# A change to a kernel

A Trainium2 kernel in Tile for eight cores. Each change is traced through the code before it is run; then its result is given, and at the end why.

## The inputs

From the reference program:

~~~python
D_MODEL = 1024
BATCH = 1
SEQ = 512
DEPTH = 1
HEAD_DIM = 64
MOBA_HEADS = D_MODEL // (2 * HEAD_DIM)
DIFF_HEADS = D_MODEL // (4 * HEAD_DIM)
MOBA_WIDTH = MOBA_HEADS * HEAD_DIM
DIFF_QK_WIDTH = DIFF_HEADS * 2 * HEAD_DIM
DIFF_V_DIM = 2 * HEAD_DIM
DIFF_WIDTH = DIFF_HEADS * DIFF_V_DIM
MIX_WIDTH = MOBA_WIDTH + DIFF_WIDTH
IN_PROJ_WIDTH = 3 * MOBA_WIDTH + 2 * DIFF_QK_WIDTH + DIFF_WIDTH
MOBA_BLOCK = 256
MOBA_TOPK = 3
MOBA_QCHUNK = 32
DENSE_QBLOCK = 128
FFN_HIDDEN = ((8 * D_MODEL + 3 * 256 - 1) // (3 * 256)) * 256
ROPE_THETA = 10000.0
RMS_EPS = 1e-6
kernel_name = "hymba_moba_diffattn_swiglu"
_drawn_inputs = setup_float32
def setup_float32(seed: int = 0) -> dict:
    key = jax.random.key(0)
    ks = jax.random.split(key, 17)
    f32 = jnp.float32
    def nrm(k, shape, scale):
        return jax.random.normal(k, shape, f32) * scale
    def gain(k, shape):
        return 1.0 + 0.02 * jax.random.normal(k, shape, f32)
    L = DEPTH
    return {
        "x": jax.random.normal(ks[0], (BATCH, SEQ, D_MODEL), f32),
        "attn_norm": gain(ks[1], (L, D_MODEL)),
        "w_in": nrm(ks[2], (L, D_MODEL, IN_PROJ_WIDTH), D_MODEL ** -0.5),
        "moba_q_norm": gain(ks[3], (L, HEAD_DIM)),
        "moba_k_norm": gain(ks[4], (L, HEAD_DIM)),
        "diff_q_norm": gain(ks[5], (L, HEAD_DIM)),
        "diff_k_norm": gain(ks[6], (L, HEAD_DIM)),
        "lambda_q1": nrm(ks[7], (L, HEAD_DIM), 0.1),
        "lambda_k1": nrm(ks[8], (L, HEAD_DIM), 0.1),
        "lambda_q2": nrm(ks[9], (L, HEAD_DIM), 0.1),
        "lambda_k2": nrm(ks[10], (L, HEAD_DIM), 0.1),
        "diff_subln": gain(ks[11], (L, DIFF_V_DIM)),
        "w_out": nrm(ks[12], (L, MIX_WIDTH, D_MODEL), MIX_WIDTH ** -0.5),
        "ffn_norm": gain(ks[13], (L, D_MODEL)),
        "w_gate": nrm(ks[14], (L, D_MODEL, FFN_HIDDEN), D_MODEL ** -0.5),
        "w_up": nrm(ks[15], (L, D_MODEL, FFN_HIDDEN), D_MODEL ** -0.5),
        "w_down": nrm(ks[16], (L, FFN_HIDDEN, D_MODEL), FFN_HIDDEN ** -0.5),
    }
def setup_float32(seed=0):
    import zlib
    import numpy as np
    out = dict(_drawn_inputs(seed))
    spreads = {}
    factors = {'attn_norm': 2.757,
     'moba_q_norm': 8.0,
     'moba_k_norm': 8.0,
     'diff_q_norm': 4.857,
     'diff_k_norm': 4.754,
     'lambda_k1': 2.926,
     'lambda_q2': 7.528,
     'lambda_k2': 8.0,
     'diff_subln': 4.741,
     'ffn_norm': 4.152}
    for name, (base, spread) in spreads.items():
        noise = np.random.default_rng([zlib.crc32(name.encode()), seed]).standard_normal(out[name].shape)
        drawn = base * np.exp(spread * noise) if base else spread * noise
        out[name] = __import__('jax').numpy.asarray(drawn.astype(out[name].dtype))
    for name, factor in factors.items():
        out[name] = (out[name] * factor).astype(out[name].dtype)
    return out
def setup_inputs():
    return {k: jnp.asarray(v).astype(jnp.bfloat16) for k, v in setup_float32(0).items()}
~~~

## The kernel

This version passes the check below.

~~~python
import math
import ml_dtypes
import numpy as np
import concourse.bass as bass
from concourse import mybir
from concourse.kernels.custom_comms.operand import get_peer_info
from concourse.libnrt import ArmIdentity
BF = mybir.dt.bfloat16
F16 = mybir.dt.float16
F32 = mybir.dt.float32
ACT = mybir.ActivationFunctionType
ALU = mybir.AluOpType
AX = mybir.AxisListType
P = 128
EPS = 1e-6
GROUPS = [list(range(8))]
HALF = 1408
CHUNKS = [(0, 512), (512, 512), (1024, 384)]
ORDER = """
xp30:pe xp10:pe ssq0:act vaT:pe xp20:pe ga:dve xp00:pe xp21:pe xp11:pe xp31:pe xe02:dve ssqs:act xe01:act xp01:pe
xsT:pe xe00:act vqT:pe mse0:dve xe03:dve vsT:pe ssq1:act gs:dve projq0:pe gb:dve epsd0:pool projk0:pe cpq0:act xsE:dve
mse1:dve rot0q0:dve a2ax:pool epsd1:pool gotx:net sqq0:act sqk0:act pe1q0:pe pe1k0:pe lnq0:act rot1q0:dve cpk0:act
lnk0:act exq0:act ssqr:dve rot0k0:dve pe2q0:pe projk1:pe rot1k0:dve mse2:dve sqk1:act rs1:pool exk0:act mse3:dve
cpk1:act lam0:pool epsd2:pool epsd3:pool projq1:pe rs3:pool lam1:dve out1q0:dve cpq1:act pe2k0:pe pe1k1:pe sqq1:act
out0q0:dve rot1k1:dve rot0q1:dve outk0:dve v0:pe pe1q1:pe rot1q1:dve lam2:act S00:pe rot0k1:dve S10:pe rs0:pool
lnk1:act S11:pe M10:dve pe2k1:pe S01:pe exk1:act M11:dve outk1:dve lnq1:act pe2q1:pe ve0:act v1:pe exq1:act rs2:pool
M00:dve out1q1:dve E11:act out0q1:dve E00:act E10:act S12:pe lam3:pool S13:pe T11:pe M01:dve M12:dve S03:pe M13:dve
ve1:act M03:dve R11:dve E01:act E12:act v2:pe ve2:dve E13:act C11:dve T12:pe E03:act v3:pe T13:pe ve3:act T10:pe
R12:dve V11:pe C12:dve V12:pe C10:act R10:dve R03:dve C13:dve O11:dve S02:pe R13:dve V10:pe O12:act lam4:pool V13:pe
T00:pe D11:pool vbT:pe O10:act D12:pool M02:dve T01:pe T03:pe D10:dve R01:dve O13:act D13:dve E02:act T02:pe a2a1:pool
C01:dve C03:dve gf:dve C00:act V03:pe V00:pe R00:dve V01:pe C02:dve R02:dve O01:dve O03:dve zx0:pe D01:dve V02:pe
O00:act got1:net D03:pool D00:dve O02:act D02:dve cb1:dve a2a0:pool cb0:dve dsq2:dve dsq3:act got0:net zx1:pe dsq0:dve
dsq1:act warm:pe dmn:dve drs:act dn1:act dn3:dve dn0:dve mT:pe warm2:pe dn2:act dT:pe mE:dve opm1:pe opm0:pe dE:dve
opd0:pe silu:act hE0:dve opd1:pe g0a:pe sq20:act x2E0:dve sq21:act ss2:pe hE2:dve g0b:pe ssl:dve x2E1:dve swap:pool
"""
def input_shard_spec():
    return {
        "w_out": (None, None, "hbm"),
        "w_gate": (None, None, "hbm"),
        "w_up": (None, None, "hbm"),
        "w_down": (None, "hbm", None),
    }
def _tables():
    pos = np.arange(512, dtype=np.float64)
    inv = 1.0 / (10000.0 ** (np.arange(0, 64, 2) / 64.0))
    ang = inv[:, None] * pos[None, :]
    cos = np.tile(np.cos(ang), (4, 1))
    sin = np.tile(np.sin(ang), (4, 1))
    t16 = np.concatenate([cos[:, :256], sin[:, :256], cos[:, 256:], sin[:, 256:]], axis=1).astype(np.float16)
    perm = np.zeros((P, P))
    for b in range(2):
        for i in range(32):
            perm[b * 64 + 32 + i, b * 64 + i] = -1.0
            perm[b * 64 + i, b * 64 + 32 + i] = 1.0
    ones = np.ones((P, P))
    blk = np.zeros((P, P))
    blk[:64, :64] = 1.0 / 64
    blk[64:, 64:] = 1.0 / 64
    i = np.arange(P)
    mq = np.where(i[None, :] > i[:, None], -1e30, 0.0)
    tb = np.concatenate([ones, blk, perm, mq], axis=1).astype(ml_dtypes.bfloat16)
    sel = np.zeros((2, 2, P, P))
    for h in range(2):
        sel[h, h] = np.eye(P)
    sel = sel.transpose(2, 0, 1, 3).reshape(P, 4 * P).astype(ml_dtypes.bfloat16)
    return t16, tb, np.eye(P).astype(ml_dtypes.bfloat16), sel
class _Plan:
    def __init__(self):
        self.ops = {}
        self.then = {}
        self.insts = {}
    def add(self, name, eng, deps, fn, alloc=None, uses=()):
        self.ops[name] = dict(eng=eng if isinstance(eng, dict) else {eng[0]: eng[1]}, deps=list(deps), fn=fn,
                              alloc=alloc, uses=([alloc] if alloc else []) + list(uses))
    def arrive(self, name, t):
        self.ops[name] = dict(at=t, deps=[])
    def run(self, order):
        for item in order.split():
            name, eng = item.split(":")
            self.insts[name] = self.ops[name]["fn"](eng)
            for issue in self.then.get(name, ()):
                issue()
def _after(tc, inst, *deps):
    for d in deps:
        tc.add_manual_dep(
            inst.ins, d.ins.name,
            mybir.DependencyInfo(mybir.DependencyClass.Sync, mybir.DependencyReason.DATA), reason="order of loads")
def kernel(tc, ins, outs):
    nc = tc.nc
    with tc.manual_schedule():
        _body(tc, nc, ins, outs)
def _body(tc, nc, ins, outs):
    x = ins["x"][0]
    out = outs[0][0]
    t16_np, tb_np, id_np, sel_np = _tables()
    t16_d = nc.inline_tensor(t16_np, name="t16")
    tb_d = nc.inline_tensor(tb_np, name="tb")
    id_d = nc.inline_tensor(id_np, name="idt")
    sel_d = nc.inline_tensor(sel_np, name="sel")
    with (
        tc.sbuf_pool(name="wts", bufs=1) as wp,
        tc.sbuf_pool(name="acts", bufs=1) as ap_,
        tc.sbuf_pool(name="work", bufs=3) as wk,
        tc.psum_pool(name="ps", bufs=8) as pp,
    ):
        def bank(name, dt=F32):
            return pp.tile([P, 2048 // (4 if dt == F32 else 2)], dt, name=name, tag="bank")
        idt = wp.tile([P, P], BF, name="idt")
        ident = idt[:]
        xt = [ap_.tile([P, 1024], BF, name=f"x{t}") for t in range(2)]
        xs = ap_.tile([P, 256], BF, name="xs")
        nc.scalar.dma_start(out=idt[:], in_=id_d[:, :])
        nc.scalar.dma_start(out=xt[1][:], in_=x[P:2 * P, :])
        nc.scalar.preload_act_table_set("natural_log_exp_and_others")
        nc.sync.dma_start(out=xt[0][:], in_=x[0:P, :])
        va = wp.tile([8, P], BF, name="va")
        nc.gpsimd.dma_start(out=va[:], in_=ins["attn_norm"][0].rearrange("(k p) -> k p", p=P))
        dummy = wp.tile([P, 512], BF, name="dummy")
        nc.vector.memset(dummy[:], 0.0)
        pid = nc.sync.partition_id()
        off64 = nc.sync.snap(pid * 64)
        srow = nc.sync.snap((pid // 4) * 128 + 256)
        scol = nc.sync.snap((pid % 4) * 256)
        vs = wp.tile([2, P], BF, name="vs")
        apid = nc.scalar.partition_id()
        acol = nc.scalar.snap((apid % 4) * 256)
        nc.scalar.dma_start(out=vs[:], in_=ins["attn_norm"][0][bass.ds(acol, 256)].rearrange("(k p) -> k p", p=P))
        nc.sync.dma_start(out=xs[:], in_=x[bass.ds(srow, P), bass.ds(scol, 256)])
        w3 = ins["w_in"][0].rearrange("(k p) e -> p k e", p=P)
        wraw = wp.tile([P, 8, 448], BF, name="wraw")
        def load_w(dst, seg):
            return nc.sync.dma_start(out=wraw[:, :, dst:dst + 64], in_=w3[:, :, seg * 512:(seg + 1) * 512][:, :, bass.ds(off64, 64)])
        t16 = wp.tile([P, 2, 2, 256], F16, name="t16")
        tb = wp.tile([P, 4, P], BF, name="tb")
        for dst, seg in ((0, 0), (64, 3), (128, 1), (192, 4)):
            load_w(dst, seg)
        vq = wp.tile([2, P], BF, name="vq")
        nc.gpsimd.dma_start(out=vq[0:1, 0:64], in_=ins["moba_q_norm"][0:1, :])
        nc.gpsimd.dma_start(out=vq[0:1, 64:128], in_=ins["diff_q_norm"][0:1, :])
        nc.gpsimd.dma_start(out=vq[1:2, 0:64], in_=ins["moba_k_norm"][0:1, :])
        nc.gpsimd.dma_start(out=vq[1:2, 64:128], in_=ins["diff_k_norm"][0:1, :])
        nc.sync.dma_start(out=t16[:, 0], in_=t16_d[:, 0:512].rearrange("p (a b) -> p a b", a=2))
        nc.sync.dma_start(out=tb[:].rearrange("p a b -> p (a b)"), in_=tb_d[:, :])
        ones, blk, perm, mq = (tb[:, i, :] for i in range(4))
        vb = wp.tile([5, P], BF, name="vb")
        lv = wp.tile([P, 4, 64], BF, name="lv")
        nc.sync.dma_start(out=vb[4:5, :], in_=ins["diff_subln"][0:1, :])
        for i, nm in enumerate(("lambda_q1", "lambda_k1", "lambda_q2", "lambda_k2")):
            nc.sync.dma_start(out=lv[:, i, :], in_=ins[nm][0:1, :].broadcast_to([P, 64]))
        xr = ap_.tile([P, 512], BF, name="xr")
        sel = wp.tile([P, 2, P], BF, name="sel")
        wo = wp.tile([P, 8, 512], BF, name="wo")
        wo_d = ins["w_out"][0].rearrange("(k p) e -> p k e", p=P)
        wg = wp.tile([P, 8, HALF], BF, name="wg")
        wu = wp.tile([P, 8, HALF], BF, name="wu")
        wd = wp.tile([P, 11, 1024], BF, name="wd")
        wd_d = ins["w_down"][0].rearrange("(k p) e -> p k e", p=P)
        off128 = nc.sync.snap((pid // 2) * 128)
        mine = nc.sync.snap((pid % 2) * 512)
        other = nc.sync.snap(512 - (pid % 2) * 512)
        selo = nc.sync.snap((pid % 2) * 256)
        def late_loads(first):
            ld = load_w(256, 2)
            _after(tc, ld, *first)
            nc.sync.dma_start(out=wraw[:, :, 320:448], in_=w3[:, :, 2560:3072][:, :, bass.ds(off128, 128)])
            nc.sync.dma_start(out=t16[:, 1], in_=t16_d[:, 512:1024].rearrange("p (a b) -> p a b", a=2))
            nc.sync.dma_start(out=vb[0:4, :], in_=ins["ffn_norm"][0][bass.ds(mine, 512)].rearrange("(k p) -> k p", p=P))
            nc.sync.dma_start(out=xr[:], in_=x[bass.ds(off128, P), bass.ds(mine, 512)])
            nc.sync.dma_start(out=sel[:].rearrange("p a b -> p (a b)"), in_=sel_d[:, bass.ds(selo, 256)])
            for k in (4, 0):
                nc.sync.dma_start(out=wo[:, k:k + 4, :], in_=wo_d[:, k:k + 4, :])
            gu_load(0, 0, 0)
            gu_load(0, 0, 1)
            gu_load(1, 0, 0)
        def gu_load(c, half, i):
            lo, n = CHUNKS[c]
            src = ins[("w_gate", "w_up")[i]][0][bass.ds(other if half else mine, 512), lo:lo + n]
            return nc.sync.dma_start(out=(wg, wu)[i][:, 4 * half:4 * half + 4, lo:lo + n], in_=src.rearrange("(k p) e -> p k e", p=P))
        def wd_load(k0, k1, lo, n):
            return nc.sync.dma_start(out=wd[:, k0:k1, lo:lo + n], in_=wd_d[:, k0:k1, lo:lo + n])
        vt = ap_.tile([P, 4, 192], BF, name="vt")
        qz = [ap_.tile([P, 512], F16, name=f"qz{m}") for m in range(2)]
        nc.vector.memset(qz[0][64:128, :], 0.0)
        nc.vector.memset(qz[1][0:64, :], 0.0)
        mh = wp.tile([P, 4], F32, name="mh")
        nc.vector.memset(mh[:], -0.5)
        pw = bank("pw")
        for i in range(5):
            nc.tensor.matmul(pw[:], lhsT=dummy[:, 0:P], rhs=dummy[:], start=True, stop=True)
        PIECES = [(0, 256), (256, 256), (512, 256), (768, 128), (896, 128)]
        DIRECT = 3
        ya = [wo[:, :, 0:256], wo[:, :, 256:512], wraw[:, :, 0:256]]
        ya += [ap_.tile([P, 8, n], BF, name=f"ya{i}")[:] for i, (lo, n) in enumerate(PIECES) if i >= DIRECT]
        STORES = [(0, 2), (2, 3), (3, 5)]
        rx = ap_.tile([P, 8, 256], F16, name="rx")
        rq8 = ap_.tile([P, 8, 1], F32, name="rq8")
        rom = ap_.tile([P, 8, 64], BF, name="rom")
        rod = ap_.tile([P, 8, 128], BF, name="rod")
        hTr = ap_.tile([P, 4, P], BF, name="hTr")
        ssr = ap_.tile([P, 1], F32, name="ssr")
        arms = [ArmIdentity(k, n=128) for k in range(128)]
        place = {a.logical: a.pa for a in arms}
        opened = tc.collective(replica_groups=GROUPS, shared_outs=[rx[:], rq8[:], rom[:], rod[:], hTr[:], ssr[:]], sems=5)
        cc = opened.__enter__()
        plan = _Plan()
        add = plan.add
        B = {}
        for nm, t in (("x0", 2.85), ("x1", 3.8), ("xs", 4.0), ("vs", 4.9), ("wq", 5.4), ("wk", 6.9), ("t16a", 7.3), ("tb", 7.7), ("fifo", 6.7),
                      ("wv", 10.9), ("t16b", 11.4), ("va", 3.1), ("vq", 4.8), ("vb", 11.4), ("lv", 8.2), ("xr", 12.5)):
            plan.arrive(nm, t)
        def E(e):
            return nc.vector if e == "dve" else nc.gpsimd
        def scaled(e, dst, src, s):
            if e == "act":
                return nc.scalar.activation(dst, src, ACT.Copy, scale=s)
            return nc.vector.tensor_scalar(out=dst, in0=src, scalar1=s, scalar2=None, op0=ALU.mult)
        def take(name, dt=F32):
            B[name] = bank(name.split(".")[0], dt)
            return B[name]
        ga = wp.tile([P, 8], F32, name="ga")
        add("vaT", ("pe", 0.05), ["va"], lambda e: nc.tensor.transpose(take("pv", BF)[:, 0:8], va[:], ident[0:8, 0:8]), alloc="pv")
        add("ga", ("dve", 0.07), ["vaT"], lambda e: nc.vector.tensor_scalar(
            out=ga[:], in0=B["pv"][:, 0:8], scalar1=1.0 / 16, scalar2=None, op0=ALU.mult), uses=["pv"])
        gb = wp.tile([P, 2], F32, name="gb")
        def f_gb(e):
            nc.vector.tensor_scalar(out=gb[:, 0:1], in0=B["pgb"][:, 0:1], scalar1=0.125, scalar2=None, op0=ALU.mult)
            nc.vector.tensor_copy(gb[:, 1:2], B["pgb"][:, 1:2])
        add("vqT", ("pe", 0.05), ["vq"], lambda e: nc.tensor.transpose(take("pgb", BF)[:, 0:2], vq[:], ident[0:2, 0:2]), alloc="pgb")
        add("gb", ("dve", 0.14), ["vqT"], f_gb, uses=["pgb"])
        gf = wp.tile([P, 5], F32, name="gf")
        def f_gf(e):
            nc.vector.tensor_copy(gf[:, 0:4], B["pgf"][:, 0:4])
            nc.vector.tensor_scalar(out=gf[:, 4:5], in0=B["pgf"][:, 4:5], scalar1=0.8, scalar2=None, op0=ALU.mult)
        add("vbT", ("pe", 0.05), ["vb"], lambda e: nc.tensor.transpose(take("pgf", BF)[:, 0:5], vb[:], ident[0:5, 0:5]), alloc="pgf")
        add("gf", ("dve", 0.14), ["vbT"], f_gf, uses=["pgf"])
        gsub = gf[:, 4:5]
        xT = ap_.tile([P, 8, 256], F16, name="xT")
        xsend = ap_.tile([P, 256], F16, name="xsend")
        qsend = ap_.tile([P, 1], F32, name="qsend")
        ss = ap_.tile([P, 4], F32, name="ss")
        mse = ap_.tile([P, 4], F32, name="mse")
        rs = ap_.tile([P, 4], F32, name="rs")
        epsd = ap_.tile([P, 4, P], BF, name="epsd")
        def f_ssq(t):
            def f(e):
                sq = wk.tile([P, 1024], BF, name="sqx")
                if e == "act":
                    nc.scalar.activation(sq[:], xt[t][:], ACT.Square, accum_out=ss[:, t:t + 1])
                else:
                    nc.vector.scalar_tensor_tensor(out=sq[:], in0=xt[t][:], scalar=1.0, in1=xt[t][:], op0=ALU.mult, op1=ALU.mult, accum_out=ss[:, t:t + 1])
            return f
        def f_xp(h, j, t):
            def f(e):
                if t == 0:
                    take(f"pt.{h}{j}", BF)
                for i in range(2):
                    k = 2 * j + i
                    nc.tensor.transpose(
                        B[f"pt.{h}{j}"][:, i * 512 + t * P:i * 512 + (t + 1) * P], xt[2 * h + t][:, k * P:(k + 1) * P], ident)
            return f
        def f_xe(h, j):
            def f(e):
                for i in range(2):
                    k = 2 * j + i
                    scaled(e, xT[:, k, :], B[f"pt.{h}{j}"][:, i * 512:i * 512 + 256], ga[:, k:k + 1])
            return f
        def f_mse(t):
            return lambda e: nc.vector.tensor_scalar(
                out=mse[:, t:t + 1], in0=ss[:, t:t + 1], scalar1=1.0 / (1024 * 256), scalar2=EPS / 256, op0=ALU.mult, op1=ALU.add)
        def f_epsd(t):
            return lambda e: E(e).tensor_scalar(out=epsd[:, t, :], in0=ident, scalar1=mse[:, t:t + 1], scalar2=EPS, op0=ALU.mult, op1=ALU.mult)
        def f_rs(t):
            return lambda e: nc.gpsimd.tensor_tensor(out=rs[:, t:t + 1], in0=mse[:, t:t + 1], in1=mh[:, 0:1], op=ALU.pow)
        for t in range(2):
            add(f"ssq{t}", {"act": 1.04, "dve": 1.14}, [f"x{t}"], f_ssq(t))
        for t in range(4):
            add(f"mse{t}", ("dve", 0.07), [f"ssq{t}" if t < 2 else "ssqr"], f_mse(t))
            add(f"epsd{t}", ("pool", 0.34), [f"mse{t}"], f_epsd(t))
            add(f"rs{t}", ("pool", 0.5), [f"mse{t}"], f_rs(t))
        for j in range(4):
            b = f"pt.0{j}"
            add(f"xp{j}0", ("pe", 0.2), ["x0"], f_xp(0, j, 0), alloc=b)
            add(f"xp{j}1", ("pe", 0.2), ["x1", f"xp{j}0"], f_xp(0, j, 1), uses=[b])
            add(f"xe0{j}", {"dve": 0.52, "act": 0.72}, [f"xp{j}1", "ga"], f_xe(0, j), uses=[b])
        gs = wp.tile([P, 2], F32, name="gs")
        send = []
        def f_xsT(e):
            pt = take("ptx", BF)
            for i in range(2):
                nc.tensor.transpose(pt[:, i * P:(i + 1) * P], xs[:, i * P:(i + 1) * P], ident)
        def f_xsE(e):
            for i in range(2):
                send.append(scaled(e, xsend[:, i * P:(i + 1) * P], B["ptx"][:, i * P:(i + 1) * P], gs[:, i:i + 1]))
        def f_ssqs(e):
            sq = wk.tile([P, 256], BF, name="sqs", bufs=1)
            acc = qsend[:]
            if e == "act":
                i = nc.scalar.activation(sq[:], xs[:], ACT.Square, accum_out=acc)
            else:
                i = nc.vector.scalar_tensor_tensor(out=sq[:], in0=xs[:], scalar=1.0, in1=xs[:], op0=ALU.mult, op1=ALU.mult, accum_out=acc)
            send.append(i)
        def f_a2ax(e):
            inc = cc.remote_dma_broadcast_einops(rx[:], xsend[:], remote_sem=cc.sems[0], repeat="R p f -> S p R f")
            inc += cc.remote_dma_broadcast_einops(rq8[:], qsend[:], remote_sem=cc.sems[0], repeat="R p f -> S p R f")
            cc.wait_inc(cc.sems[0], inc, acquire=[rx[:], rq8[:]])
            late_loads(send)
        add("vsT", ("pe", 0.05), ["vs"], lambda e: nc.tensor.transpose(take("pvs", BF)[:, 0:2], vs[:], ident[0:2, 0:2]), alloc="pvs")
        add("gs", ("dve", 0.07), ["vsT"], lambda e: nc.vector.tensor_scalar(
            out=gs[:], in0=B["pvs"][:, 0:2], scalar1=1.0 / 16, scalar2=None, op0=ALU.mult), uses=["pvs"])
        add("xsT", ("pe", 0.2), ["xs"], f_xsT, alloc="ptx")
        add("xsE", {"dve": 0.4, "act": 0.5}, ["xsT", "gs"], f_xsE, uses=["ptx"])
        add("ssqs", {"dve": 0.34, "act": 0.4}, ["xs"], f_ssqs)
        add("a2ax", ("pool", 0.5), ["xsE", "ssqs"], f_a2ax)
        add("gotx", ("net", 2.35), ["a2ax", "fifo"], lambda e: None)
        add("ssqr", ("dve", 0.08), ["gotx"], lambda e: nc.vector.tensor_reduce(
            out=ss[:, 2:4], in_=rq8[:].rearrange("p (t j) o -> p t (j o)", t=2), axis=AX.X, op=ALU.add))
        XDEP = [[f"xe0{j}" for j in range(4)], ["gotx"]]
        def x_moving(h, k):
            if h == 0:
                return xT[:, k, :]
            return rx[:, k // 2:8:4, (k % 2) * P:(k % 2 + 1) * P]
        def x_rows(t, k):
            if t < 2:
                return xT[:, k, t * P:(t + 1) * P]
            return rx[:, 4 * (t - 2) + k // 2, (k % 2) * P:(k % 2 + 1) * P]
        kT = ap_.tile([P, 512], F16, name="kT")
        T = {}
        def f_proj(n, h):
            lo = {"q": 0, "k": 128}[n]
            def f(e):
                pq = take(f"pq.{n}{h}")
                for k in range(8):
                    nc.tensor.matmul(pq[:, 0:256] if h == 0 else pq[:, 0:256].rearrange("p (a b) -> p a b", a=2), lhsT=wraw[:, k, lo:lo + P], rhs=x_moving(h, k), start=(k == 0), stop=(k == 7))
            return f
        def f_cp(n, h):
            def f(e):
                T["g", n, h] = wk.tile([P, 256], F16, name="qg", bufs=4)
                g = gb[:, 0:1] if n == "q" else gb[:, 1:2]
                nc.scalar.activation(T["g", n, h][:], B[f"pq.{n}{h}"][:, 0:256], ACT.Copy, scale=g)
            return f
        def f_sq(n, h):
            def f(e):
                T["s", n, h] = wk.tile([P, 256], BF, name="sqq", bufs=4)
                nc.scalar.activation(T["s", n, h][:], B[f"pq.{n}{h}"][:, 0:256], ACT.Square)
            return f
        def f_rot(n, h, i):
            def f(e):
                T[i, n, h] = wk.tile([P, 256], F16, name=f"rot{i}", bufs=4)
                E(e).tensor_tensor(out=T[i, n, h][:], in0=T["g", n, h][:], in1=t16[:, h, i, :], op=ALU.mult)
            return f
        def f_pe1(n, h):
            def f(e):
                pm = take(f"pm.{n}{h}")
                nc.tensor.matmul(pm[:, 0:256], lhsT=ones, rhs=epsd[:, 2 * h:2 * h + 2, :].rearrange("p a b -> p (a b)"), start=True, stop=False)
                nc.tensor.matmul(pm[:, 0:256], lhsT=blk, rhs=T["s", n, h][:], start=False, stop=True)
            return f
        def f_pe2(n, h):
            def f(e):
                pr = take(f"pr.{n}{h}")
                nc.tensor.matmul(pr[:, 0:256], lhsT=ident, rhs=T[0, n, h][:], start=True, stop=False)
                nc.tensor.matmul(pr[:, 0:256], lhsT=perm, rhs=T[1, n, h][:], start=False, stop=True)
            return f
        def f_ln(n, h):
            def f(e):
                T["r", n, h] = wk.tile([P, 256], F32, name="rq", bufs=4)
                nc.scalar.activation(T["r", n, h][:], B[f"pm.{n}{h}"][:, 0:256], ACT.Ln)
            return f
        def f_ex(n, h):
            return lambda e: nc.scalar.activation(T["r", n, h][:], T["r", n, h][:], ACT.Exp, scale=-0.5)
        def f_out(n, h, p0, m, d):
            return lambda e: nc.vector.tensor_tensor(
                out=d[p0:p0 + m, h * 256:(h + 1) * 256], in0=B[f"pr.{n}{h}"][p0:p0 + m, 0:256], in1=T["r", n, h][p0:p0 + m, :], op=ALU.mult)
        for h in range(2):
            for n in "qk":
                b, c, d = f"pq.{n}{h}", f"pm.{n}{h}", f"pr.{n}{h}"
                add(f"proj{n}{h}", ("pe", 0.95 if h == 0 else 1.06), ["w" + n] + XDEP[h], f_proj(n, h), alloc=b)
                add(f"cp{n}{h}", ("act", 0.36), [f"proj{n}{h}", "gb"], f_cp(n, h), uses=[b])
                add(f"sq{n}{h}", ("act", 0.26), [f"proj{n}{h}"], f_sq(n, h), uses=[b])
                for i in range(2):
                    add(f"rot{i}{n}{h}", {"dve": 0.2, "pool": 0.63}, [f"cp{n}{h}", "t16a" if h == 0 else "t16b"], f_rot(n, h, i))
                add(f"pe1{n}{h}", ("pe", 0.27), [f"sq{n}{h}", f"epsd{2 * h}", f"epsd{2 * h + 1}", "tb"], f_pe1(n, h), alloc=c)
                add(f"pe2{n}{h}", ("pe", 0.27), [f"rot0{n}{h}", f"rot1{n}{h}", "tb"], f_pe2(n, h), alloc=d)
                add(f"ln{n}{h}", ("act", 0.26), [f"pe1{n}{h}"], f_ln(n, h), uses=[c])
                add(f"ex{n}{h}", ("act", 0.31), [f"ln{n}{h}"], f_ex(n, h))
                if n == "q":
                    add(f"out1q{h}", ("dve", 0.33), [f"ex{n}{h}", f"pe2{n}{h}"], f_out(n, h, 64, 64, qz[1]), uses=[d])
                    add(f"out0q{h}", ("dve", 0.33), [f"ex{n}{h}", f"pe2{n}{h}"], f_out(n, h, 0, 64, qz[0]), uses=[d])
                else:
                    add(f"outk{h}", ("dve", 0.33), [f"ex{n}{h}", f"pe2{n}{h}"], f_out(n, h, 0, P, kT), uses=[d])
        def f_v(t):
            def f(e):
                pv_ = take(f"pvv.{t}")
                for k in range(8):
                    nc.tensor.matmul(pv_[:, 0:192], lhsT=x_rows(t, k), rhs=wraw[:, k, 256:448], start=(k == 0), stop=(k == 7))
            return f
        def f_ve(t):
            def f(e):
                scaled(e, vt[:, t, :], B[f"pvv.{t}"][:, 0:192], rs[:, t:t + 1])
            return f
        for t in range(4):
            add(f"v{t}", ("pe", 0.8), ["wv"] + XDEP[t // 2], f_v(t), alloc=f"pvv.{t}")
            add(f"ve{t}", {"act": 0.3, "dve": 0.33}, [f"v{t}", f"rs{t}"], f_ve(t), uses=[f"pvv.{t}"])
        so = [ap_.tile([P, 8, 64], BF, name="som"), ap_.tile([P, 8, 128], BF, name="sod")]
        ro = [rom, rod]
        VT, DV = [vt[:, :, 0:64], vt[:, :, 64:192]], [64, 128]
        def f_S(m, t):
            def f(e):
                w = (t + 1) * P
                s = take(f"s.{m}{t}")
                nc.tensor.matmul(s[:, 0:w], lhsT=qz[m][:, t * P:w], rhs=kT[:, 0:w], start=True, stop=False)
                nc.tensor.matmul(s[:, t * P:w], lhsT=ident, rhs=mq, start=False, stop=True)
            return f
        def f_M(m, t):
            def f(e):
                w = (t + 1) * P
                T["nm", m, t] = wk.tile([P, 1], F32, name="nm", bufs=8)
                nc.vector.tensor_reduce(out=T["nm", m, t][:], in_=B[f"s.{m}{t}"][:, 0:w], axis=AX.X, op=ALU.max, negate=True)
            return f
        def f_E(m, t):
            def f(e):
                w = (t + 1) * P
                T["sm", m, t] = wk.tile([P, 1], F32, name="sm", bufs=8)
                T["p", m, t] = wk.tile([P, 512], BF, name="pb", bufs=8)
                return nc.scalar.activation(T["p", m, t][:, 0:w], B[f"s.{m}{t}"][:, 0:w], ACT.Exp, bias=T["nm", m, t][:], accum_out=T["sm", m, t][:])
            return f
        def f_T(m, t):
            def f(e):
                pt = take(f"ptp.{m}{t}", BF)
                for k in range(t + 1):
                    nc.tensor.transpose(pt[:, k * P:(k + 1) * P], T["p", m, t][:, k * P:(k + 1) * P], ident)
            return f
        def f_C(m, t):
            def f(e):
                w = (t + 1) * P
                T["pT", m, t] = wk.tile([P, 512], BF, name="pT", bufs=8)
                src = B[f"ptp.{m}{t}"][:, 0:w]
                if e == "act":
                    nc.scalar.copy(T["pT", m, t][:, 0:w], src)
                else:
                    nc.vector.tensor_copy(T["pT", m, t][:, 0:w], src)
            return f
        def f_R(m, t):
            def f(e):
                T["rc", m, t] = wk.tile([P, 1], F32, name="rc", bufs=8)
                nc.vector.reciprocal(T["rc", m, t][:], T["sm", m, t][:])
            return f
        def f_V(m, t):
            def f(e):
                po = take(f"po.{m}{t}")
                for k in range(t + 1):
                    nc.tensor.matmul(po[:, 0:DV[m]], lhsT=T["pT", m, t][:, k * P:(k + 1) * P], rhs=VT[m][:, k, :], start=(k == 0), stop=(k == t))
            return f
        def f_O(m, t):
            def f(e):
                return scaled(e, so[m][:, 2 * t, :], B[f"po.{m}{t}"][:, 0:DV[m]], T["rc", m, t][:])
            return f
        def f_D(m, t):
            def f(e):
                dst, src = so[m][:, 2 * t + 1, :], so[m][:, 2 * t, :]
                return nc.scalar.copy(dst, src) if e == "act" else E(e).tensor_copy(dst, src)
            return f
        for m in (1, 0):
            for t in range(4):
                w = (t + 1) * P
                n = f"{m}{t}"
                hs = range(t // 2 + 1)
                add("S" + n, ("pe", 0.066 + w / 1950), [f"out{m}q{t // 2}"] + [f"outk{h}" for h in hs], f_S(m, t), alloc="s." + n)
                add("M" + n, ("dve", 0.07 + w / 960), ["S" + n], f_M(m, t), uses=["s." + n])
                add("E" + n, ("act", 0.24 + w / 1200), ["M" + n], f_E(m, t), uses=["s." + n])
                add("T" + n, ("pe", 0.066 * (t + 1)), ["E" + n], f_T(m, t), alloc="ptp." + n)
                add("C" + n, {"dve": 0.07 + w / 1920, "act": 0.15 + w / 1200}, ["T" + n], f_C(m, t), uses=["ptp." + n])
                add("V" + n, ("pe", 0.066 * (t + 1)), ["C" + n] + [f"ve{k}" for k in range(t + 1)], f_V(m, t), alloc="po." + n)
                add("R" + n, ("dve", 0.08), ["E" + n], f_R(m, t))
                add("O" + n, {"act": 0.25 if m else 0.2, "dve": 0.26 if m else 0.2}, ["V" + n, "R" + n], f_O(m, t), uses=["po." + n])
                add("D" + n, {"pool": 0.3, "dve": 0.12, "act": 0.2}, ["O" + n], f_D(m, t))
        def paced(at, gates, *loads):
            def issue():
                for i, load in enumerate(loads):
                    ld = load()
                    if not i:
                        _after(tc, ld, *[plan.insts[g] for g in gates])
            plan.then.setdefault(at, []).append(issue)
        def gul(*a):
            return lambda: gu_load(*a)
        paced("a2a1", [f"{w}1{t}" for t in range(4) for w in "OD"], gul(1, 0, 1))
        paced("a2a0", [f"{w}0{t}" for t in range(4) for w in "OD"], gul(0, 1, 0), gul(0, 1, 1), gul(1, 1, 0), gul(1, 1, 1))
        paced("swap", ["ssl"], gul(2, 0, 0), gul(2, 0, 1), gul(2, 1, 0), gul(2, 1, 1),
              lambda: wd_load(0, 6, 0, 512), lambda: wd_load(6, 11, 0, 512), lambda: wd_load(0, 11, 512, 256),
              lambda: wd_load(0, 11, 768, 256))
        def a2a(m):
            inc = cc.remote_dma_broadcast_einops(ro[m][:], so[m][:], remote_sem=cc.sems[1 + m], rearrange="R p S f -> S p R f")
            cc.wait_inc(cc.sems[1 + m], inc, acquire=[ro[m][:]])
        for m in (1, 0):
            add(f"a2a{m}", ("pool", 0.5), [f"{w}{m}{t}" for t in range(4) for w in "OD"] + (["gotx"] if m else ["got1"]), lambda e, m=m: a2a(m))
            add(f"got{m}", ("net", 1.7 if m else 1.35), [f"a2a{m}"], lambda e: None)
        lp = ap_.tile([P, 2, 64], F32, name="lp")
        ls = ap_.tile([P, 2], F32, name="ls")
        le = ap_.tile([P, 2], F32, name="le")
        nlam = ap_.tile([P, 1], F32, name="nlam")
        lam0 = 0.8 - 0.6 * math.exp(0.0)
        add("lam0", ("pool", 0.4), ["lv"], lambda e: nc.gpsimd.tensor_tensor(out=lp[:], in0=lv[:, 0:4:2, :], in1=lv[:, 1:4:2, :], op=ALU.mult))
        add("lam1", ("dve", 0.2), ["lam0"], lambda e: nc.vector.tensor_reduce(out=ls[:], in_=lp[:], axis=AX.X, op=ALU.add))
        add("lam2", ("act", 0.1), ["lam1"], lambda e: nc.scalar.activation(le[:], ls[:], ACT.Exp))
        add("lam3", ("pool", 0.2), ["lam2"], lambda e: nc.gpsimd.tensor_tensor(out=nlam[:], in0=le[:, 1:2], in1=le[:, 0:1], op=ALU.subtract))
        add("lam4", ("pool", 0.2), ["lam3"], lambda e: nc.gpsimd.tensor_scalar(out=nlam[:], in0=nlam[:], scalar1=-lam0, scalar2=None, op0=ALU.add))
        mT = ap_.tile([P, 8, P], BF, name="mT")
        cb = ap_.tile([P, 4, P], F32, name="cb")
        dss = ap_.tile([P, 4], F32, name="dss")
        drs = ap_.tile([P, 4], F32, name="drs")
        dn = ap_.tile([P, 4, P], BF, name="dn")
        def f_cb(i):
            return lambda e: nc.vector.scalar_tensor_tensor(
                out=cb[:, 2 * i:2 * i + 2, :], in0=rod[:, 4 * i + 1:4 * i + 4:2, :], scalar=nlam[:], in1=rod[:, 4 * i:4 * i + 4:2, :],
                op0=ALU.mult, op1=ALU.add)
        for i in range(2):
            add(f"cb{i}", ("dve", 0.4), ["got1", "lam4"], f_cb(i))
        def f_dsq(j):
            def f(e):
                jk = wk.tile([P, P], F32, name="jk", bufs=4)
                if e == "act":
                    nc.scalar.activation(jk[:], cb[:, j, :], ACT.Square, accum_out=dss[:, j:j + 1])
                else:
                    nc.vector.scalar_tensor_tensor(out=jk[:], in0=cb[:, j, :], scalar=1.0, in1=cb[:, j, :], op0=ALU.mult, op1=ALU.mult, accum_out=dss[:, j:j + 1])
            return f
        def f_drs(e):
            nc.scalar.activation(drs[:], drs[:], ACT.Ln)
            nc.scalar.activation(drs[:], drs[:], ACT.Exp, scale=-0.5)
        def f_dT(e):
            pt = take("ptd", BF)
            for j in range(4):
                nc.tensor.transpose(pt[:, j * P:(j + 1) * P], dn[:, j, :], ident)
        def f_mT(e):
            pt = take("ptm", BF)
            for i in range(4):
                nc.tensor.transpose(pt[:, i * P:(i + 1) * P], rom[:, 2 * i:2 * i + 2, :].rearrange("p a b -> p (a b)"), ident)
        def f_mE(e):
            src = B["ptm"][:, 0:512].rearrange("p (a b) -> p a b", a=4)
            if e == "act":
                nc.scalar.copy(mT[:, 0:4, :], src)
            else:
                nc.vector.tensor_copy(mT[:, 0:4, :], src)
        for j in range(4):
            add(f"dsq{j}", {"dve": 0.2, "act": 0.3}, [f"cb{j // 2}"], f_dsq(j))
            add(f"dn{j}", {"dve": 0.2, "act": 0.26}, ["drs"], lambda e, j=j: scaled(e, dn[:, j, :], cb[:, j, :], drs[:, j:j + 1]))
        add("dmn", ("dve", 0.07), [f"dsq{j}" for j in range(4)], lambda e: nc.vector.tensor_scalar(
            out=drs[:], in0=dss[:], scalar1=1.0 / 128, scalar2=EPS, op0=ALU.mult, op1=ALU.add))
        add("drs", ("act", 0.34), ["dmn"], f_drs)
        add("silu", ("act", 1.28), ["drs"], lambda e: nc.scalar.preload_act_table_set("silu_and_others"))
        add("warm2", ("pe", 0.53), ["mT"], lambda e: [f_warm(e) for i in range(2)], uses=["pw2"])
        add("dT", ("pe", 0.26), ["warm2"] + [f"dn{j}" for j in range(4)], f_dT, alloc="ptd")
        add("dE", {"dve": 0.4, "act": 0.58}, ["dT", "gf"], lambda e: scaled(
            e, mT[:, 4:8, :], B["ptd"][:, 0:512].rearrange("p (a b) -> p a b", a=4), gsub), uses=["ptd"])
        add("mT", ("pe", 0.26), ["got0", "warm"], f_mT, alloc="ptm")
        add("mE", {"dve": 0.33, "act": 0.58}, ["mT"], f_mE, uses=["ptm"])
        def f_warm(e):
            nc.tensor.matmul(B["pw2"][:], lhsT=dummy[:, 0:P], rhs=dummy[:], start=True, stop=True)
        def f_warm0(e):
            take("pw2")
            for i in range(3):
                f_warm(e)
        add("warm", ("pe", 0.8), ["a2a0"], f_warm0, alloc="pw2")
        started = {}
        def f_zx(n):
            def f(e):
                po = take(f"po{n}")
                nc.tensor.matmul(po[:, 0:256], lhsT=dummy[:, 0:P], rhs=dummy[:, 0:256], start=True, stop=False)
                for i in range(2):
                    fb = 2 * n + i
                    nc.tensor.matmul(po[:, i * P:(i + 1) * P], lhsT=xr[:, fb * P:(fb + 1) * P], rhs=ident, start=False, stop=False)
            return f
        def f_op(n, lo):
            def f(e):
                started[n] = started.get(n, 0) + 1
                for i in range(2):
                    fb = 2 * n + i
                    for k in range(lo, lo + 4):
                        nc.tensor.matmul(B[f"po{n}"][:, i * P:(i + 1) * P], lhsT=wo[:, k, fb * P:(fb + 1) * P], rhs=mT[:, k, :],
                                         start=False, stop=started[n] == 2 and i == 1 and k == lo + 3)
            return f
        for n in range(2):
            add(f"zx{n}", ("pe", 0.27), ["xr"], f_zx(n), alloc=f"po{n}")
            add(f"opm{n}", ("pe", 0.53), ["mE", f"zx{n}"], f_op(n, 0), uses=[f"po{n}"])
            add(f"opd{n}", ("pe", 0.53), ["dE", f"zx{n}"], f_op(n, 4), uses=[f"po{n}"])
        hT = ap_.tile([P, 4, P], BF, name="hT")
        x2T = ap_.tile([P, 4, P], BF, name="x2T")
        sq2 = ap_.tile([P, 4, P], BF, name="sq2")
        ssl = ap_.tile([P, 1], F32, name="ssl")
        r2 = ap_.tile([P, 1], F32, name="r2")
        def f_hE(k0):
            def f(e):
                src = B[f"po{k0 // 2}"][:, 0:256]
                if e == "dve":
                    return nc.vector.tensor_tensor(
                        out=hT[:, k0:k0 + 2, :], in0=src.rearrange("p (a b) -> p a b", a=2),
                        in1=gf[:, k0:k0 + 2].unsqueeze(2).broadcast_to([P, 2, P]), op=ALU.mult)
                for i in range(2):
                    inst = nc.scalar.activation(hT[:, k0 + i, :], src[:, i * P:(i + 1) * P], ACT.Copy, scale=gf[:, k0 + i:k0 + i + 1])
                return inst
            return f
        def f_x2E(n):
            def f(e):
                src = B[f"po{n}"][:, 0:256].rearrange("p (a b) -> p a b", a=2)
                if e == "act":
                    nc.scalar.copy(x2T[:, 2 * n:2 * n + 2, :], src)
                else:
                    nc.vector.tensor_copy(x2T[:, 2 * n:2 * n + 2, :], src)
            return f
        def f_sq2(n):
            return lambda e: nc.scalar.activation(
                sq2[:, 2 * n:2 * n + 2, :], B[f"po{n}"][:, 0:256].rearrange("p (a b) -> p a b", a=2), ACT.Square)
        def f_ss2(e):
            pss = take("pss")
            for k in range(4):
                nc.tensor.matmul(pss[:, 0:1], lhsT=sq2[:, k, :], rhs=ones[:, 0:1], start=(k == 0), stop=(k == 3))
        def f_swap(e):
            for arm in tc.SwitchCoreId(engines=[mybir.EngineType.Pool], n=128):
                to = get_peer_info(arm.pa, place[arm.logical ^ 1])
                back = get_peer_info(place[arm.logical ^ 1], arm.pa)
                for sem, dst, src in ((cc.sems[3], hTr, hT), (cc.sems[4], ssr, ssl)):
                    cc.remote_dma(dst[:], src[:], remote_sem=sem, pid=to.peer_pid, routing_id=to.peer_routing_id, dma_engine_mask=to.peer_dma_mask)
                    cc.wait_inc(sem, back.peer_dma_mask.bit_count(), acquire=[dst[:]])
        def f_g0(lo):
            def f(e):
                for i in range(2):
                    if lo == 0:
                        take(f"gu{i}")
                    for k in range(lo, lo + 2):
                        nc.tensor.matmul(B[f"gu{i}"][:], lhsT=hT[:, k, :], rhs=(wg, wu)[i][:, k, 0:512], start=(k == 0), stop=False)
            return f
        for n in range(2):
            k0 = 2 * n
            add(f"hE{k0}", {"dve": 0.34, "act": 0.5}, [f"opm{n}", f"opd{n}", "gf"], f_hE(k0), uses=[f"po{n}"])
            add(f"sq2{n}", ("act", 0.3), [f"opm{n}", f"opd{n}"], f_sq2(n), uses=[f"po{n}"])
            add(f"x2E{n}", {"dve": 0.34, "act": 0.3}, [f"opm{n}", f"opd{n}"], f_x2E(n), uses=[f"po{n}"])
        add("ss2", ("pe", 0.1), ["sq20", "sq21"], f_ss2, alloc="pss")
        add("ssl", ("dve", 0.07), ["ss2"], lambda e: nc.vector.tensor_copy(ssl[:], B["pss"][:, 0:1]), uses=["pss"])
        add("swap", ("pool", 0.5), ["ssl", "hE0", "hE2"], f_swap)
        add("g0a", ("pe", 1.05), ["hE0"], f_g0(0), alloc="gu0", uses=["gu1"])
        add("g0b", ("pe", 1.05), ["hE2", "g0a"], f_g0(2), uses=["gu0", "gu1"])
        plan.run(ORDER)
        opened.__exit__(None, None, None)
        opened = tc.collective(replica_groups=GROUPS, shared_outs=[wo[:], wraw[:]] + ya[DIRECT:], sems=len(PIECES) + DIRECT)
        cc = opened.__enter__()
        nc.vector.tensor_tensor(out=r2[:], in0=ssl[:], in1=ssr[:], op=ALU.add)
        nc.vector.tensor_scalar(out=r2[:], in0=r2[:], scalar1=1.0 / 1024, scalar2=EPS, op0=ALU.mult, op1=ALU.add)
        nc.gpsimd.tensor_tensor(out=r2[:], in0=r2[:], in1=mh[:, 0:1], op=ALU.pow)
        aT = ap_.tile([P, 11, P], BF, name="aT")
        gu = {(0, 0): B["gu0"], (0, 1): B["gu1"]}
        def gate_up(c, half):
            lo, n = CHUNKS[c]
            for i in range(2):
                if (c, i) not in gu:
                    gu[c, i] = bank("pgu")
                for k in range(4):
                    nc.tensor.matmul(gu[c, i][:, 0:n], lhsT=(hT, hTr)[half][:, k, :], rhs=(wg, wu)[i][:, 4 * half + k, lo:lo + n],
                                     start=half == 0 and k == 0, stop=half == 1 and k == 3)
        aas = {}
        def act(c):
            lo, n = CHUNKS[c]
            sg = wk.tile([P, 512], BF, name="sg")
            nc.scalar.activation(sg[:, 0:n], gu[c, 0][:, 0:n], ACT.Silu, scale=r2[:])
            aas[c] = wk.tile([P, 512], BF, name="aa")
            nc.vector.scalar_tensor_tensor(out=aas[c][:, 0:n], in0=gu[c, 1][:, 0:n], scalar=r2[:], in1=sg[:, 0:n], op0=ALU.mult, op1=ALU.mult)
        def actT(c):
            lo, n = CHUNKS[c]
            pt = bank("pta", BF)
            for i in range(n // P):
                nc.tensor.transpose(pt[:, i * P:(i + 1) * P], aas[c][:, i * P:(i + 1) * P], ident)
            nc.vector.tensor_copy(aT[:, lo // P:(lo + n) // P, :], pt[:, 0:n].rearrange("p (a b) -> p a b", b=P))
        gate_up(1, 0)
        gate_up(0, 1)
        act(0)
        gate_up(1, 1)
        actT(0)
        act(1)
        gate_up(2, 0)
        actT(1)
        gate_up(2, 1)
        act(2)
        y = ap_.tile([P, 1024], BF, name="y")
        pd = {}
        def down(i, fs):
            lo, n = PIECES[i]
            if i not in pd:
                pd[i] = bank("pd")
            for f in fs:
                nc.tensor.matmul(pd[i][:, 0:n], lhsT=aT[:, f, :], rhs=wd[:, f, lo:lo + n], start=(f == 0), stop=False)
        def y_piece(i):
            lo, n = PIECES[i]
            for k in range(lo // P, (lo + n) // P):
                nc.tensor.matmul(pd[i][:, k * P - lo:(k + 1) * P - lo], lhsT=x2T[:, k % 4, :], rhs=sel[:, k // 4, :], start=False, stop=(k + 1) * P == lo + n)
            if i % 2 == 0 and i < DIRECT:
                nc.vector.tensor_copy(y[:, lo:lo + n], pd[i][:, 0:n])
            else:
                nc.scalar.copy(y[:, lo:lo + n], pd[i][:, 0:n])
        down(0, range(0, 7))
        actT(2)
        down(0, range(7, 11))
        y_piece(0)
        for i in range(1, len(PIECES)):
            down(i, range(11))
            y_piece(i)
        done = cc.sems[len(PIECES):]
        for arm in tc.SwitchCoreId(engines=[mybir.EngineType.Pool], n=128):
            rank = arm.logical % 8
            root = place[arm.logical - rank]
            if rank:
                to = get_peer_info(arm.pa, root)
                for i, (lo, n) in enumerate(PIECES[:DIRECT]):
                    cc.remote_dma(ya[i][:, rank, :], y[:, lo:lo + n], remote_sem=cc.sems[i], local_sem=done[i],
                                  pid=to.peer_pid, routing_id=to.peer_routing_id, dma_engine_mask=to.peer_dma_mask)
            else:
                total = sum(get_peer_info(place[arm.logical + r], root).peer_dma_mask.bit_count() for r in range(1, 8))
                cc.wait_entry_barrier(synchronizes=[wo[:], wraw[:]])
                for i in range(DIRECT):
                    cc.wait_inc(cc.sems[i], total, acquire=[ya[i]])
        for i in range(DIRECT, len(PIECES)):
            lo, n = PIECES[i]
            inc = cc.remote_dma_broadcast_einops(ya[i], y[:, lo:lo + n], remote_sem=cc.sems[i], repeat="R p f -> S p R f")
            cc.wait_inc(cc.sems[i], inc, acquire=[ya[i]])
        for arm in tc.SwitchCoreId(engines=[mybir.EngineType.Pool], n=128):
            rank = arm.logical % 8
            if rank:
                to = get_peer_info(arm.pa, place[arm.logical - rank])
                for i, (lo, n) in enumerate(PIECES[:DIRECT]):
                    cc.wait_inc(done[i], to.peer_dma_mask.bit_count(), acquire_for_writing=[y[:, lo:lo + n]], block_collective=True)
        opened.__exit__(None, None, None)
        for i0, i1 in STORES:
            lo0, hi0 = PIECES[i0][0], sum(PIECES[i1 - 1])
            yo = ap_.tile([P, 4, hi0 - lo0], BF, name=f"yo{i0}")
            for i in range(i0, i1):
                lo, n = PIECES[i]
                a = 1 if i < DIRECT else 0
                sl = slice(lo - lo0, lo - lo0 + n)
                nc.vector.tensor_tensor(out=yo[:, a:4, sl], in0=ya[i][:, 2 * a:8:2, :], in1=ya[i][:, 2 * a + 1:8:2, :], op=ALU.add)
                if a:
                    nc.vector.tensor_tensor(out=yo[:, 0, sl], in0=y[:, lo:lo + n], in1=ya[i][:, 1, :], op=ALU.add)
            nc.sync.dma_start(out=out[:, lo0:hi0].rearrange("(a p) f -> p a f", p=P), in_=yo[:])
~~~

## The check

Each version is built for the chip and then run in the instruction-level simulator with its race detector on. The run must end, and the outputs must be finite and agree with the reference within bounds. A version can fail by a data race, a semaphore race, a deadlock, NaN or inf, wrong values, a read of memory that it has not written, or a refusal by the build. The simulator fills memory that was never written with NaN and refuses most reads of bytes that still belong to an earlier tile. Tile gives a tile its slot at its first write; tiles of one tag take their slots in the order in which the code first writes them, while other ready work may be reordered; a deadlock over slots is found when the kernel is built.

## Change 1, to the kernel above

~~~diff
--- before.py
+++ after.py
@@ -188,10 +188,10 @@
         for i in range(5):
             nc.tensor.matmul(pw[:], lhsT=dummy[:, 0:P], rhs=dummy[:], start=True, stop=True)
         PIECES = [(0, 256), (256, 256), (512, 256), (768, 128), (896, 128)]
-        DIRECT = 3
+        DIRECT = 5
         ya = [wo[:, :, 0:256], wo[:, :, 256:512], wraw[:, :, 0:256]]
-        ya += [ap_.tile([P, 8, n], BF, name=f"ya{i}")[:] for i, (lo, n) in enumerate(PIECES) if i >= DIRECT]
-        STORES = [(0, 2), (2, 3), (3, 5)]
+        ya += [ap_.tile([P, 8, n], BF, name=f"ya{i}")[:] for i, (lo, n) in enumerate(PIECES) if i >= 3]
+        STORES = [(0, 1), (1, 2), (2, 3), (3, 5)]
         rx = ap_.tile([P, 8, 256], F16, name="rx")
         rq8 = ap_.tile([P, 8, 1], F32, name="rq8")
         rom = ap_.tile([P, 8, 64], BF, name="rom")
@@ -639,7 +639,7 @@
         add("g0b", ("pe", 1.05), ["hE2", "g0a"], f_g0(2), uses=["gu0", "gu1"])
         plan.run(ORDER)
         opened.__exit__(None, None, None)
-        opened = tc.collective(replica_groups=GROUPS, shared_outs=[wo[:], wraw[:]] + ya[DIRECT:], sems=len(PIECES) + DIRECT)
+        opened = tc.collective(replica_groups=GROUPS, shared_outs=[wo[:], wraw[:]] + ya[3:], sems=len(PIECES) + DIRECT)
         cc = opened.__enter__()
         nc.vector.tensor_tensor(out=r2[:], in0=ssl[:], in1=ssr[:], op=ALU.add)
         nc.vector.tensor_scalar(out=r2[:], in0=r2[:], scalar1=1.0 / 1024, scalar2=EPS, op0=ALU.mult, op1=ALU.add)
@@ -689,7 +689,7 @@
             lo, n = PIECES[i]
             for k in range(lo // P, (lo + n) // P):
                 nc.tensor.matmul(pd[i][:, k * P - lo:(k + 1) * P - lo], lhsT=x2T[:, k % 4, :], rhs=sel[:, k // 4, :], start=False, stop=(k + 1) * P == lo + n)
-            if i % 2 == 0 and i < DIRECT:
+            if i == 0:
                 nc.vector.tensor_copy(y[:, lo:lo + n], pd[i][:, 0:n])
             else:
                 nc.scalar.copy(y[:, lo:lo + n], pd[i][:, 0:n])
@@ -711,7 +711,7 @@
                                   pid=to.peer_pid, routing_id=to.peer_routing_id, dma_engine_mask=to.peer_dma_mask)
             else:
                 total = sum(get_peer_info(place[arm.logical + r], root).peer_dma_mask.bit_count() for r in range(1, 8))
-                cc.wait_entry_barrier(synchronizes=[wo[:], wraw[:]])
+                cc.wait_entry_barrier(synchronizes=[wo[:], wraw[:]] + ya[3:])
                 for i in range(DIRECT):
                     cc.wait_inc(cc.sems[i], total, acquire=[ya[i]])
         for i in range(DIRECT, len(PIECES)):
@@ -734,5 +734,5 @@
                 sl = slice(lo - lo0, lo - lo0 + n)
                 nc.vector.tensor_tensor(out=yo[:, a:4, sl], in0=ya[i][:, 2 * a:8:2, :], in1=ya[i][:, 2 * a + 1:8:2, :], op=ALU.add)
                 if a:
-                    nc.vector.tensor_tensor(out=yo[:, 0, sl], in0=y[:, lo:lo + n], in1=ya[i][:, 1, :], op=ALU.add)
+                    (nc.vector if i < 3 else nc.gpsimd).tensor_tensor(out=yo[:, 0, sl], in0=y[:, lo:lo + n], in1=ya[i][:, 1, :], op=ALU.add)
             nc.sync.dma_start(out=out[:, lo0:hi0].rearrange("(a p) f -> p a f", p=P), in_=yo[:])
~~~

### Trace

1. The diff in order.
 - `DIRECT` goes from 3 to 5. The extra `ya` tiles are still built for `i >= 3`. `STORES` becomes four groups.
 - The second collective's `shared_outs` uses `ya[3:]`, and `sems=len(PIECES) + DIRECT` goes from 8 to 10.
 - `y_piece`: only piece 0 is evacuated by `nc.vector.tensor_copy`, the others by `nc.scalar.copy`.
 - `wait_entry_barrier` in the root arm adds `ya[3:]` to `synchronizes`.
 - The first half of the slot 0 sum runs on `nc.gpsimd` for pieces 3 and 4.
 - Loops over `PIECES[:DIRECT]` and `range(DIRECT, len(PIECES))` change trip counts.

2. Shapes and list lengths. `ya` has three aliased entries, `wo[:, :, 0:256]`, `wo[:, :, 256:512]` and `wraw[:, :, 0:256]`, then two tiles `[P, 8, 128]` for i = 3 and 4. Five entries serve five pieces, and `ya[3:]` is exactly the two tiles, as `ya[DIRECT:]` was before. Nothing is out of range.

3. Semaphores. `done = cc.sems[5:]` has five entries, indices 5 to 9. Arrivals use `cc.sems[0]` to `cc.sems[4]`. Each piece has one arrival semaphore on the root and one `done` semaphore on the sender, so no two pieces share one. On the root, semaphore 3 receives the increments of senders 1 to 7, whose mask bit counts are summed into `total`; the wait is for the whole sum. A partial count cannot satisfy it. This closes for i = 0, for i = 3 and for i = 4.

4. Does an unfinished send from `y` survive the collective? The last SwitchCoreId waits `done[i]` for all five i with `block_collective=True` on each sender, using `to.peer_dma_mask.bit_count()`, the same mask as the send. The loop bound is `PIECES[:DIRECT]` in both places, so pieces 3 and 4 are waited for as well.

5. The broadcast loop is now `range(5, 5)`, which issues nothing. What went with it: `cc.remote_dma_broadcast_einops(ya[i], ...)`, which filled `ya[3]` and `ya[4]` on every core, and `cc.wait_inc(cc.sems[i], inc, acquire=[ya[i]])`, which every core ran. The replacements write `ya[i][:, rank, :]` at the root only (`to = get_peer_info(arm.pa, root)`) and wait in the `else` arm only, where rank is 0.

6. Entry to the root's buffers. The root could have local accesses to `ya[3:]` before remote data lands; none exist earlier in the code. `wo` was read by `opm` and `opd`, and `wraw` by the projections; those remain in `synchronizes`. The new names are listed there too, and `shared_outs` names them as it did before, so arrival before readiness is not opened by this hunk.

7. PSUM evacuation. `y_piece(2)` moves from VectorE to ScalarE. `pd[2]` is fp32, the output `y[:, 512:768]` is bf16 in SBUF, and pieces are disjoint columns of `y`. The bank is read by one engine after its last matmul. It is legal, and the dependency is of the same kind as for piece 1.

8. The final adds. For piece 3 the new GpSimd operation reads `y[:, 768:896]` and `ya[3][:, 1, :]` and writes `yo[:, 0, 0:128]`. All are in SBUF; the Trainium skill forbids GpSimd only PSUM. VectorE writes `yo[:, 1:4, 0:128]`, a disjoint part. The store of group (3, 5) reads the whole `yo`, so it depends on both engines.

9. Store groups: (0,1) gives columns 0 to 256, (1,2) 256 to 512, (2,3) 512 to 768, (3,5) 768 to 1024. Names `yo0`, `yo1`, `yo2`, `yo3` differ. The bytes are 2048 per partition each, 8192 in all; before, 4096 + 2048 + 2048 = 8192. Space does not grow.

10. Which slots does the final sum read at the root? With `a = 1`, `in0=ya[i][:, 2:8:2, :]` and `in1=ya[i][:, 3:8:2, :]` cover slots 2 to 7, and slot 1 goes into `yo[:, 0]`. Slot 0 is not read and `y` stands in for it. Slots 1 to 7 are written by ranks 1 to 7. For i = 3 and 4, `a` is now 1 as well, so the root's values are complete: row block 0 is rank 0 plus rank 1, and so on.

11. Who writes the same bytes on ranks 1 to 7? The adds and the store stand outside any SwitchCoreId, so all eight cores execute them. For i = 0 to 2 on rank 5, `ya[i]` is `wo` or `wraw[:, :, 0:256]`, filled by `wo_d` loads and by `load_w` for 0, 64, 128, 192. The numbers are meaningless there but written and finite. For i = 3 on rank 5, `ya[3]` is its own tile of `ap_`. A search for writers finds no memset, no load, and no matmul evacuation; the only send aims at the root, and the only acquire is in the root's arm.

12. Could the bytes have been written under another name? `ap_` has `bufs=1`, and each tile there carries its own name, hence its own tag. `ya3` and `ya4` therefore share no slot with an earlier tile of that pool, and all pools live to the end of the body. So on ranks 1 to 7 the VectorE add reads slots 2 to 7 of never-written memory, and the GpSimd add reads slot 1. In the simulator those bytes are NaN, so `yo3` becomes NaN, and `nc.sync.dma_start` stores it to columns 768 to 1024 of those cores' `out`.

13. Does the discarded nature of those outputs save it? On ranks 1 to 7 pieces 0 to 2 were already meaningless in the passing code, so only the root's values can be compared. Whether the simulator tests reads and finiteness on the other cores is not printed. The check does list a read of unwritten memory as a failure in itself, and that read occurs on seven cores on every schedule.

14. Weighing. Semaphores, sends, shapes and space close. The certain fault is the read of `ya[3]` and `ya[4]` on seven cores after the broadcast that filled them was lost; the NaN is its consequence. The forecast is a failure for reading never-written memory, with some doubt because the root's own result would be right.

Verdict before the run: it reads memory that it has not written, or goes out of bounds (chance of passing: 35 in 100).

### Result

The version read memory that it had not written, or went out of bounds.

~~~text
concourse.bass_interp.WorkerFailure: Worker process crashed during simulation: 2 (exit code 1), 3 (exit code 1), 5 (exit code 1), 8 (exit code 1)
Worker 2 raised RuntimeError: Attempt to read data for sbuf tensor ya3_167 (id: 29) accessed memory that's uninitialized
(The other workers' errors are in this exception's `raised`, and on stderr.)
~~~

## Trying a fix

Steps 11 and 12 found it: `ya3_167` on worker 2 is the tile `ya3`, which only the lost broadcast filled off the root. `ya4` has the same slip. Each core needs a local first write of both before the second collective opens, keeping all five sends direct.

~~~diff
--- before.py
+++ after.py
@@ -192,4 +192,6 @@
         ya = [wo[:, :, 0:256], wo[:, :, 256:512], wraw[:, :, 0:256]]
         ya += [ap_.tile([P, 8, n], BF, name=f"ya{i}")[:] for i, (lo, n) in enumerate(PIECES) if i >= 3]
+        for late in ya[3:]:
+            nc.gpsimd.memset(late, 0.0)
         STORES = [(0, 1), (1, 2), (2, 3), (3, 5)]
         rx = ap_.tile([P, 8, 256], F16, name="rx")
~~~

Every core now writes all of `ya3` and `ya4` before anything reads them, so ranks 1 to 7 add finite zeros. The new risk is at the root, where the zeros must land before the remote rows. Both tiles are in `shared_outs` and `synchronizes`, the cover that `wo` already has for its earlier loads. No space is added. A fault hidden behind the first, in the ten semaphores or the GpSimd adds, remains possible but looks unlikely. Chance of passing: 88 in 100.

The patched version passed the check.

The run confirms that the two memsets clear the refused read and that no second fault showed; it was not a chip run. The patch only quiets the check: the zeros reach nothing but the output of ranks 1 to 7, which is not the result, and the root's values are the same with or without them. It keeps all five sends direct. "Each core needs a local first write" is too wide: on rank 0 the sends fill slots 1 to 7, the only ones read, so only ranks 1 to 7 need one; a memset inside the `if rank:` arm would be another place to try (not run).

## Why change 1 failed

A VectorE or GpSimd add that reads SBUF bytes that were never written is refused, on whichever core it runs; the rule is the check's own. Before the change, `DIRECT = 3` kept the broadcast for pieces 3 and 4, which wrote their tiles on all eight cores, while pieces 0 to 2 used `wo` and `wraw`, which hold loaded weights.

The seven cores' first 768 output columns are already meaningless in the passing kernel, so the root alone can carry the result.

On a chip. Only the checker objects to this; by the code and the pages no harm to the result on a chip follows (not run).

The trace in hindsight. The forecast was right, by the true cause. Steps 5, 11 and 12 decided it.

Step 1 is false in "The first half of the slot 0 sum": the GpSimd line does the whole `yo[:, 0, sl]` add, all 128 columns, for pieces 3 and 4.

Step 12 is false in "so `yo3` becomes NaN, and `nc.sync.dma_start` stores it": the read itself raised the error. Step 14's "the NaN is its consequence" falls with it.

Step 13's doubt, whether reads on other cores are tested, is settled: they are. The message lists four crashed workers, so "on seven cores" rests on the code. The patched version passed, so the semaphores, sends and store groups that the trace closed hold in the check too.

To carry over. When an all-core broadcast is replaced by sends to one root, check every later read that all cores still execute, and find who writes those bytes on the cores that no longer receive.
